# A change to a kernel

A Trainium2 kernel in Tile. Each change is traced through the code before it is run; then its result is given, and at the end why.

## The inputs

From the reference program:

~~~python
D_MODEL = 1024
BATCH = 1
SEQ = 256
DEPTH = 2
GRID_W = 64
NORM_EPS = 1e-6
NA_HEADS = 8
NA_HEAD_DIM = 64
NA_WIDTH = NA_HEADS * NA_HEAD_DIM
NA_KH_MAX = 8
NA_KW = 16
SSD_D_INNER = D_MODEL
SSD_HEAD_DIM = 64
SSD_HEADS = SSD_D_INNER // SSD_HEAD_DIM
SSD_GROUPS = 4
SSD_STATE = 128
SSD_CONV = 4
SSD_CHUNK = 128
SSD_CONV_DIM = SSD_D_INNER + 2 * SSD_GROUPS * SSD_STATE
DT_MIN = 0.001
DT_MAX = 0.1
EVEN_SPLITS = [NA_WIDTH, 2 * NA_WIDTH, 3 * NA_WIDTH,
               3 * NA_WIDTH + SSD_D_INNER,
               3 * NA_WIDTH + SSD_D_INNER + SSD_CONV_DIM]
EVEN_IN_WIDTH = 3 * NA_WIDTH + SSD_D_INNER + SSD_CONV_DIM + 2 * SSD_HEADS
EVEN_MIX_WIDTH = NA_WIDTH + SSD_D_INNER
GQA_HEADS = 16
GQA_KV_HEADS = 4
GQA_HEAD_DIM = 64
GQA_Q_WIDTH = GQA_HEADS * GQA_HEAD_DIM
GQA_KV_WIDTH = GQA_KV_HEADS * GQA_HEAD_DIM
ODD_IN_WIDTH = GQA_Q_WIDTH + 2 * GQA_KV_WIDTH
ROPE_THETA = 10000.0
Q_BLOCK = 128
FFN_HIDDEN = -(-8 * D_MODEL // (3 * 256)) * 256
N_ODD = DEPTH // 2
def setup_inputs(seed=0):
    out = dict(first_inputs(seed))
    for name, value in second_inputs(seed + 1).items():
        if name != "x":
            out[name + "_2"] = value
    return out
def setup_inputs(seed=0):
    import zlib
    import numpy as np
    out = dict(_drawn_inputs(seed))
    spreads = {}
    factors = {'na_q_norm': 8.0,
     'na_k_norm': 8.0,
     'na_rel_bias': 8.0,
     'ssd_conv_b': 4.103,
     'ssd_D': 6.524,
     'ssd_out_norm': 3.158,
     'odd_mix_norm': 8.0,
     'gqa_q_norm': 8.0,
     'gqa_k_norm': 8.0,
     'ffn_norm': 2.9,
     'g_attn_grp_2': 21.872,
     'g_pool_grp_2': 22.448,
     'g_ple_2': 20.202,
     'g_mix_pre_2': 8.0,
     'pool_scale_2': 8.0,
     'g_mix_post_2': 8.0,
     'g_ffn_pre_2': 8.0,
     'g_ffn_post_2': 8.0}
    for name, (base, spread) in spreads.items():
        noise = np.random.default_rng([zlib.crc32(name.encode()), seed]).standard_normal(out[name].shape)
        drawn = base * np.exp(spread * noise) if base else spread * noise
        out[name] = __import__('jax').numpy.asarray(drawn.astype(out[name].dtype))
    for name, factor in factors.items():
        out[name] = (out[name] * factor).astype(out[name].dtype)
    return out
~~~

## The kernel

This version passes the check below. Parts that the changes do not touch are left out, as marked.

~~~python
import math
from contextlib import ExitStack
import concourse.bass as bass
import concourse.tile as tile
from concourse import mybir
from concourse._compat import with_exitstack
F32 = mybir.dt.float32
F32R = mybir.dt.float32r
I32 = mybir.dt.int32
AF = mybir.ActivationFunctionType
ALU = mybir.AluOpType
AX = mybir.AxisListType
PSUM = bass.MemoryType.PSUM
P = 128
D = 1024
T = 256
NT = 2
# ... lines 18 to 35 left out
for _n, _w in (("dt_bias", 32), ("A_log", 32), ("D", 16), ("gq", 64), ("gk", 64), ("b_f", 8)):
# ... lines 37 to 41 left out
for _n, _w in (
    ("ident", 128), ("ones", 128), ("up", 128), ("lo", 128), ("sgt", 128), ("slt", 128),
# ... lines 44 to 49 left out
def model_kernel(ctx, tc, a, out, stop=None):
    nc = tc.nc
    vec, act, pe, gp = nc.vector, nc.scalar, nc.tensor, nc.gpsimd
# ... lines 53 to 64 left out
    def cc(name):
        return cst[:, CV[name][0]:CV[name][1]]
    def brow(name):
        return bv[:, BV[name][0]:BV[name][1]]
    ident = cc("ident")
    mhalf = cpool.tile([P, 16], F32, tag="mhalf", name="mhalf")
    gp.memset(mhalf, -0.5)
    def acc_tile(nm):
        return ps.tile([P, 512], F32, tag="acc", name=nm, bufs=4)
    def sc_tile(nm):
# ... lines 75 to 80 stand in the diff
        res = []
        for i in range(0, kn, 2):
            n = min(2, kn - i)
# ... lines 84 to 91 stand in the diff
    def mm3(acc, x2, w2, start, stop):
        pe.matmul(acc, lhsT=x2[0], rhs=w2[0], start=start, stop=False)
        pe.matmul(acc, lhsT=x2[0], rhs=w2[1], start=False, stop=False)
        pe.matmul(acc, lhsT=x2[1], rhs=w2[0], start=False, stop=stop)
    later = []
    def defer(n, fn):
        later.append([n, fn])
# ... lines 99 to 104 left out
    def flush():
        while later:
            tick()
    def run(gen, n=None):
        while n is None or n > 0:
# ... lines 110 to 113 left out
            if n is not None:
                n -= 1
    def gemm(src, K, xf, done, nm, touter=0, kfirst=0, klast=None, accs=None, cols=512, pre=None):
        klast = K if klast is None else klast
        if accs is None:
            accs = [acc_tile(f"acc_{nm}_{t}") for t in range(NT)]
# ... lines 120 to 126 stand in the diff
                    pend.append((k, ws[i]))
                    continue
                for t in range(NT):
                    mm3(accs[t][:, 0:cols], xf(k, t), ws[i], k == 0, k == K - 1)
                if k == K - 1:
# ... lines 132 to 135 left out
        if pend:
            for t in range(NT):
                for k, w in pend:
                    mm3(accs[t][:, 0:cols], xf(k, t), w, k == 0, k == K - 1)
# ... lines 140 to 142 left out
    def gp_rms(ss_ap, n, width, nm):
        ms = sm.tile([P, n], F32, tag="gms", name=f"ms_{nm}", bufs=4)
        r = sm.tile([P, n], F32, tag="gr", name=f"r_{nm}", bufs=8)
        gp.tensor_scalar(out=ms, in0=ss_ap, scalar1=1.0 / width, scalar2=EPS, op0=ALU.mult, op1=ALU.add)
        gp.tensor_tensor(out=r, in0=ms, in1=mhalf[:, 0:n], op=ALU.pow)
        return r
    def sqsum(src, acc_ap, nm):
        j = sm.tile([P, 512], F32, tag="junk", name=f"junk_{nm}", bufs=1)
        act.activation(j[:, 0:src.shape[-1]], src, AF.Square, accum_out=acc_ap)
    def softplus(v, n, nm):
# ... lines 153 to 157 left out
        vec.scalar_tensor_tensor(out=nv, in0=v, scalar=-1.0, in1=v, op0=ALU.mult, op1=ALU.min)
        act.activation(e, nv, AF.Exp)
        vec.tensor_scalar(out=z, in0=e, scalar1=2.0, scalar2=None, op0=ALU.add)
        vec.reciprocal(out=z, in_=z)
        vec.tensor_tensor(out=z, in0=z, in1=e, op=ALU.mult)
        vec.tensor_tensor(out=z2, in0=z, in1=z, op=ALU.mult)
        vec.tensor_scalar(out=q, in0=z2, scalar1=1.0 / 17.0, scalar2=None, op0=ALU.mult)
        for d in (15, 13, 11, 9, 7, 5, 3):
            vec.scalar_tensor_tensor(out=q, in0=q, scalar=1.0 / d, in1=z2, op0=ALU.add, op1=ALU.mult)
        vec.scalar_tensor_tensor(out=q, in0=q, scalar=1.0, in1=z, op0=ALU.add, op1=ALU.mult)
        vec.tensor_scalar(out=z2, in0=v, scalar1=0.0, scalar2=None, op0=ALU.max)
        vec.scalar_tensor_tensor(out=q, in0=q, scalar=2.0, in1=z2, op0=ALU.mult, op1=ALU.add)
        return q
    def split_T(src, t, dst, kbase, gname, g0, nm, n=4):
        tp = tp_tile(f"tp_{nm}")
        for j in range(n):
            pe.transpose(tp[:, j * P:(j + 1) * P], src[:, j * P:(j + 1) * P], ident)
        if gname is None:
            h = dst[0][:, t, kbase:kbase + n, :]
            l = dst[1][:, t, kbase:kbase + n, :]
            tv = tp[:, 0:n * P].rearrange("p (k c) -> p k c", k=n)
            act.copy(h, tv)
            vec.tensor_tensor(out=l, in0=tv, in1=h.bitcast(F32), op=ALU.subtract)
            return
        for j in range(n):
            tv = tp[:, j * P:(j + 1) * P]
            h = dst[0][:, t, kbase + j, :]
            l = dst[1][:, t, kbase + j, :]
            g = pcol(gname, g0 + j)
            act.activation(h, tv, AF.Copy, scale=g)
            vec.scalar_tensor_tensor(out=l, in0=tv, scalar=g, in1=h.bitcast(F32),
                                     op0=ALU.mult, op1=ALU.subtract)
    def xT_alloc(nm):
        return tuple(cpool.tile([P, NT, KD, P], F32R, tag=f"xT{s}", name=f"xT{s}_{nm}") for s in "hl")
    def xT_acc(xT):
        return lambda k, t: (xT[0][:, t, k, :], xT[1][:, t, k, :])
    class Prep:
        def __init__(self, gname, nm):
            self.g, self.nm = gname, nm
# ... lines 197 to 200 left out
        def half(self, n, t):
            xh = x[t][:, n * 512:(n + 1) * 512]
            split_T(xh, t, self.xT, 4 * n, self.g, 4 * n, f"{self.nm}_{n}_{t}")
            sqsum(xh, self.ss[t][:, n:n + 1], f"{self.nm}_{n}_{t}")
            self.cnt[t] += 1
            if self.cnt[t] == 2:
                s = sm.tile([P, 1], F32, tag="sst", name=f"sst_{self.nm}_{t}")
                gp.tensor_tensor(out=s, in0=self.ss[t][:, 0:1], in1=self.ss[t][:, 1:2], op=ALU.add)
                self.r[t] = gp_rms(s, 1, D, f"{self.nm}_{t}")
    def resid(n, t, acc):
        xh = x[t][:, n * 512:(n + 1) * 512]
        vec.tensor_tensor(out=xh, in0=acc, in1=xh, op=ALU.add)
    def ffn_up(pool, src, xT, r, nm, touter0=0):
        hT = []
        for c in range(FC):
            hh = pool.tile([P, NT, 2, P], F32R, tag=f"hh{c}", name=f"hh{c}_{nm}")
            hl = pool.tile([P, NT, 2, P], F32R, tag=f"hl{c}", name=f"hl{c}_{nm}")
            hT.append((hh, hl))
        rh, rc = [], []
        for t in range(NT):
            u = sm.tile([P, 1], F32, tag="rh", name=f"rh_{nm}_{t}", bufs=4)
            v = sm.tile([P, 1], F32, tag="rc", name=f"rc_{nm}_{t}", bufs=4)
            gp.tensor_scalar(out=u, in0=r[t], scalar1=0.5, scalar2=None, op0=ALU.mult)
            gp.tensor_tensor(out=v, in0=u, in1=r[t], op=ALU.mult)
            rh.append(u)
            rc.append(v)
        for c in range(FC):
            hids = [None, None]
            def done(t, acc, c=c, hids=hids):
                th = pool.tile([P, 256], F32, tag="th", name=f"th_{nm}_{c}_{t}", bufs=2)
                tg = pool.tile([P, 256], F32, tag="tg", name=f"tg_{nm}_{c}_{t}", bufs=2)
                hid = pool.tile([P, 256], F32, tag="hid", name=f"hid_{nm}_{c}_{t}", bufs=3)
                act.activation(th, acc[:, 0:256], AF.Tanh, scale=rh[t])
                vec.scalar_tensor_tensor(out=tg, in0=th, scalar=1.0, in1=acc[:, 0:256],
                                         op0=ALU.add, op1=ALU.mult)
# ... lines 236 to 238 left out
                if t == 1:
                    tp = tp_tile(f"tph_{nm}_{c}")
                    tv = tp.rearrange("p (t k c) -> p t k c", t=2, k=2)
                    for tt in range(NT):
                        for j in range(2):
                            pe.transpose(tv[:, tt, j, :], hids[tt][:, j * P:(j + 1) * P], ident)
                    act.copy(hT[c][0], tv)
                    vec.tensor_tensor(out=hT[c][1], in0=tv, in1=hT[c][0].bitcast(F32), op=ALU.subtract)
            run(gemm(src[c], KD, xT_acc(xT), done, f"{nm}u{c}", touter=touter0 if c == 0 else 0))
        return lambda k, t: (hT[k // 2][0][:, t, k % 2, :], hT[k // 2][1][:, t, k % 2, :])
    def attn_unit(pool, nm, qk, nk, bias, vf, oap, after=None):
# ... lines 250 to 252 left out
        def scores():
# ... lines 254 to 259 left out
            src = sv
            if bias is not None:
                vec.tensor_tensor(out=pvw, in0=sv, in1=bias(), op=ALU.add)
                src = pvw
            mx = sm.tile([P, 2], F32, tag="mx", name=f"mx_{nm}", bufs=4)
            su = sm.tile([P, 2], F32, tag="su", name=f"su_{nm}", bufs=4)
            vec.tensor_reduce(out=mx, in_=src, axis=AX.X, op=ALU.max, negate=True)
            for h in range(2):
                act.activation(pvw[:, h, :], src[:, h, :], AF.Exp, bias=mx[:, h:h + 1],
# ... lines 269 to 271 left out
        def transposes():
            tp = tp_tile(f"pt_{nm}")
            for i in range(n):
                pe.transpose(tp[:, i * P:(i + 1) * P], st["p"][:, i * P:(i + 1) * P], ident)
            pT = pool.tile([P, 512], F32, tag="pT", name=f"pT_{nm}", bufs=2)
            act.copy(pT[:, 0:n * P], tp[:, 0:n * P])
            st["pT"] = pT
        def values():
# ... lines 280 to 286 left out
            vec.tensor_tensor(out=oap, in0=ov, in1=st["su"].unsqueeze(2).to_broadcast([P, 2, 64]), op=ALU.mult)
            if after is not None:
# ... lines 289 to 303 left out
    with ExitStack() as ph:
        E = ph.enter_context(tc.tile_pool(name="E", bufs=1))
        h0 = cpool.tile([P, KD, T], F32R, tag="xTh", name="h0")
        l0 = cpool.tile([P, KD, T], F32R, tag="xTl", name="l0")
        nc.sync.dma_start(pv, a["pvec"])
        warm = sm.tile([P, 1], F32, tag="warm", name="warm", bufs=1)
        act.activation(warm, mhalf[:, 0:1], AF.Exp)
        xts = [E.tile([P, 4, T], F32, tag="xs", name=f"xt{i}", bufs=2) for i in range(2)]
# ... lines 312 to 319 stand in the diff
                vec.tensor_scalar(out=h0[:, k, :], in0=xt, scalar1=g, scalar2=None, op0=ALU.mult)
                vec.scalar_tensor_tensor(out=l0[:, k, :], in0=xt, scalar=g,
# ... lines 322 to 327 stand in the diff
        nc.sync.dma_start(bv, a["bvec"].partition_broadcast(P))
        ss = sm.tile([P, 2], F32, tag="ss0", name="ss_in")
        rbc = E.tile([P, T], F32, tag="rbc", name="rbc")
        rps = sc_tile("rps")
        r0, rh0 = [], []
        for t in range(NT):
            j = E.tile([P, D], F32, tag="cb3", name=f"xj{t}", bufs=3)
            act.activation(j, x[t], AF.Square, accum_out=ss[:, t:t + 1])
            r = gp_rms(ss[:, t:t + 1], 1, D, f"in{t}")
            r0.append(r)
# ... lines 338 to 347 stand in the diff
        gp.tensor_scalar(out=cb, in0=pv[:, PV["conv_b"][0]:PV["conv_b"][1]], scalar1=0.5, scalar2=None, op0=ALU.mult)
        xpads = []
        for i in range(3):
            xp = E.tile([P, 260], F32, tag=f"xp{i}", name=f"xp{i}")
            gp.memset(xp[:, 0:2], 0.0)
            gp.memset(xp[:, 258:260], 0.0)
            xpads.append(xp)
        bc = [E.tile([P, 2, T], F32, tag="bc", name=f"bc{i}", bufs=4) for i in range(4)]
        xs = [E.tile([P, D], F32, tag="xs", name=f"xs{t}", bufs=2) for t in range(NT)]
        def xbc_chunk(c):
            accs = [acc_tile(f"xbc{c}_{j}") for j in range(4)]
            for k0 in range(0, KD, 4):
                ws = wload(a["w_xbc"][c], k0, 4, f"xbc{c}")
                for i in range(4):
                    k = k0 + i
                    wh, wl = ws[i]
                    for j in range(4):
                        cs = slice(j * P, (j + 1) * P)
                        d = accs[j][:, 0:T]
                        pe.matmul(d, lhsT=wh[:, cs], rhs=h0[:, k, :], start=k == 0, stop=False)
                        pe.matmul(d, lhsT=wh[:, cs], rhs=l0[:, k, :], start=False, stop=False)
                        pe.matmul(d, lhsT=wl[:, cs], rhs=h0[:, k, :], start=False, stop=k == KD - 1)
# ... lines 370 to 373 left out
            for j in range(4):
                ch = c * 4 + j
                xp = xpads[j % 3]
                vec.tensor_tensor(out=xp[:, 2:258], in0=accs[j][:, 0:T], in1=rbc, op=ALU.mult)
# ... lines 378 to 384 stand in the diff
                if c >= 2:
                    dst = bc[(c - 2) * 2 + j // 2][:, j % 2, :]
                else:
                    dst = E.tile([P, T], F32, tag="xsT", name=f"xsT{ch}", bufs=4)
                    sT.append(dst)
                vec.scalar_tensor_tensor(out=dst, in0=th, scalar=1.0, in1=y, op0=ALU.add, op1=ALU.mult)
            if c < 2:
                for t in range(NT):
                    tp = tp_tile(f"txs{c}_{t}")
                    for j in range(4):
                        pe.transpose(tp[:, j * P:(j + 1) * P], sT[j][:, t * P:(t + 1) * P], ident)
                    act.copy(xs[t][:, c * 512:(c + 1) * 512], tp)
            tick()
            yield
        qkv = [[E.tile([P, 512], F32, tag="q2", name=f"qkv{c}_{t}", bufs=6) for t in range(NT)] for c in range(3)]
        def done_qk(c):
            def done(t, acc):
                s = qkv[c][t]
                act.activation(s, acc, AF.Copy, scale=r0[t])
                j = E.tile([P, 512], F32, tag="sp", name=f"qj{c}_{t}", bufs=3)
                act.activation(j, s, AF.Square)
                s8 = sm.tile([P, 8], F32, tag="s8", name=f"s8_{c}_{t}")
                vec.tensor_reduce(out=s8, in_=j.rearrange("p (h d) -> p h d", h=8), axis=AX.X, op=ALU.add)
                r8 = gp_rms(s8, 8, 64, f"qk{c}_{t}")
                sv = s.rearrange("p (h d) -> p h d", h=8)
                gp.tensor_tensor(out=sv, in0=sv, in1=r8.unsqueeze(2).to_broadcast([P, 8, 64]), op=ALU.mult)
            return done
        dv = sm.tile([P, NT, 2, 16], F32, tag="dv", name="dv", bufs=1)
        def done_v(i):
            def done(t, acc):
                act.activation(qkv[2][t][:, i * 256:(i + 1) * 256], acc[:, 0:256], AF.Copy, scale=r0[t])
                vec.scalar_tensor_tensor(out=dv[:, t, i, :], in0=acc[:, 256:272], scalar=r0[t],
                                         in1=brow("dt_bias")[:, i * 16:(i + 1) * 16], op0=ALU.mult, op1=ALU.add)
# ... lines 418 to 420 left out
        gp.tensor_scalar(out=gq8, in0=pcol("na_q", 0), scalar1=0.125, scalar2=None, op0=ALU.mult)
        def qk_T(c):
            halves = []
            for i in range(2):
                qt = E.tile([P, 2, T], F32, tag="y2", name=f"qkT{c}_{i}", bufs=4)
                tp = tp_tile(f"tqk{c}_{i}")
                tv = tp.rearrange("p (j t c) -> p j t c", j=2, t=2)
                for t in range(NT):
                    for j in range(2):
                        pe.transpose(tv[:, j, t, :], qkv[c][t][:, (2 * i + j) * P:(2 * i + j + 1) * P], ident)
                act.activation(qt, tp.rearrange("p (j s) -> p j s", j=2), AF.Copy,
                               scale=gq8 if c == 0 else pcol("na_k", 0))
# ... lines 433 to 438 stand in the diff
        run(xbc_chunk(3))
        run(gemm(a["w_vdt"][0], KD, x0, done_v(0), "ev0", cols=272))
        run(gemm(a["w_vdt"][1], KD, x0, done_v(1), "ev1", cols=272))
        qk_T(1)
# ... lines 443 to 450 left out
        for i, (m, t, d) in enumerate((("up", 1, 0), ("sgt", 0, 0), ("lo", 0, 1), ("slt", 1, 1))):
            pe.matmul(cps[:, i * 16:(i + 1) * 16], lhsT=cc(m), rhs=av[:, t, d, :], start=True, stop=True)
# ... lines 453 to 456 left out
        vec.tensor_tensor(out=wde[:, 0, :], in0=eac[:, 1, :], in1=dtv[:, 0, 0, :], op=ALU.mult)
        vec.tensor_tensor(out=wde[:, 1, :], in0=eac[:, 3, :], in1=dtv[:, 1, 1, :], op=ALU.mult)
        nao = [E.tile([P, 512], F32, tag=f"nao{t}", name=f"nao{t}") for t in range(NT)]
        mA = tuple(E.tile([P, NT, 4, P], F32R, tag=f"mA{s}", name=f"mA{s}") for s in "hl")
        def na_unit(t, pr):
            i, e = pr // 2, pr % 2
            def bias():
                b = E.tile([P, 2, T], F32, tag="am", name=f"nab{t}_{pr}", bufs=4)
                nc.sync.dma_start(b, a["na_bias"][t, pr])
                gp.tensor_tensor(out=b, in0=b, in1=cc("namask").unsqueeze(1).to_broadcast([P, 2, T]), op=ALU.add)
                return b
            def qk(h, acc):
                s = slice(e * 64, (e + 1) * 64)
                pe.matmul(acc, lhsT=qkT[0][i][s, h, t * P:(t + 1) * P], rhs=qkT[1][i][s, h, :], start=True, stop=True)
            return attn_unit(E, f"na{t}_{pr}", qk, T, bias,
                             lambda h, kt: qkv[2][kt].rearrange("p (j e d) -> p j e d", e=2, d=64)[:, 2 * i + h, e, :],
                             nao[t].rearrange("p (j e d) -> p j e d", e=2, d=64)[:, 2 * i:2 * i + 2, e, :],
                             after=(lambda: split_T(nao[t], t, mA, 0, None, 0, f"nao{t}")) if pr == 3 else None)
# ... lines 475 to 479 left out
        cbd = E.tile([P, NT, 4, P], F32, tag="cb3", name="cbd", bufs=3)
        cbo = E.tile([P, NT, 4, P], F32, tag="cb3", name="cbo", bufs=3)
        for s in range(NT):
            for gp2 in range(2):
# ... lines 484 to 488 left out
                gs = slice(2 * gp2, 2 * gp2 + 2)
                act.copy(cbd[:, s, gs, :], sv[:, :, s * P:(s + 1) * P])
                act.copy(cbo[:, s, gs, :], sv[:, :, (1 - s) * P:(2 - s) * P])
        ysb, ops, mB = {}, {}, []
        def ssd_unit(t, g):
            hf, gi = g // 2, g % 2
            hs = slice(8 * hf, 8 * hf + 8)
            cs = slice(512 * hf, 512 * hf + 512)
            so = 1 - t
            g4 = slice(4 * g, 4 * g + 4)
            st = {}
            def decays():
                sc = tp_tile(f"seg{t}_{g}")
                for d in range(2):
                    am = E.tile([P, 4, P], F32, tag="am", name=f"am{t}_{g}_{d}", bufs=4)
                    gp.tensor_tensor(out=am, in0=cc("up" if d == 0 else "lo").unsqueeze(1).to_broadcast([P, 4, P]),
                                     in1=av[:, t, d, g4].unsqueeze(2).to_broadcast([P, 4, P]), op=ALU.mult)
                    pe.matmul(sc, lhsT=cc("sgt" if d == 0 else "slt"), rhs=am.rearrange("p h l -> p (h l)"),
                              start=d == 0, stop=d == 1)
                dw = E.tile([P, 4, P], F32, tag="q2", name=f"dw{t}_{g}", bufs=6)
                gp.tensor_tensor(out=dw, in0=cc("lo").unsqueeze(1).to_broadcast([P, 4, P]),
                                 in1=dtv[:, t, 1, g4].unsqueeze(2).to_broadcast([P, 4, P]), op=ALU.mult)
                for h in range(4):
                    vec.scalar_tensor_tensor(out=dw[:, h, :], in0=cc("up"),
                                             scalar=dtv[:, t, 0, 4 * g + h:4 * g + h + 1],
                                             in1=dw[:, h, :], op0=ALU.mult, op1=ALU.add)
                m = E.tile([P, 4, P], F32, tag="sp", name=f"m{t}_{g}", bufs=3)
                act.activation(m, sc.rearrange("p (h l) -> p h l", h=4), AF.Exp)
                vec.tensor_tensor(out=m, in0=m, in1=dw, op=ALU.mult)
                vec.tensor_tensor(out=m, in0=m, in1=cbd[:, t, g, :].unsqueeze(1).to_broadcast([P, 4, P]), op=ALU.mult)
                if gi == 0:
                    we = E.tile([P, 8, 64], F32, tag="q2", name=f"xe_{t}_{hf}", bufs=6)
                    gp.tensor_tensor(out=we, in0=xs[so][:, cs].rearrange("p (h d) -> p h d", h=8),
                                     in1=wde[:, so, hs].unsqueeze(2).to_broadcast([P, 8, 64]), op=ALU.mult)
                    xD = E.tile([P, 8, 64], F32, tag="bc", name=f"xD_{t}_{hf}", bufs=4)
                    gp.tensor_tensor(out=xD, in0=xs[t][:, cs].rearrange("p (h d) -> p h d", h=8),
                                     in1=brow("D")[:, hs].unsqueeze(2).to_broadcast([P, 8, 64]), op=ALU.mult)
                    ops[t, hf] = (we, xD)
                st["m"] = m
            def products():
# ... lines 529 to 539 left out
                if gi == 1:
                    y = E.tile([P, 8, 64], F32, tag="y2", name=f"y_{t}_{hf}", bufs=4)
                    vec.tensor_tensor(out=y, in0=op.rearrange("p (h d) -> p h d", h=8),
                                      in1=ea[t][:, hs].unsqueeze(2).to_broadcast([P, 8, 64]), op=ALU.mult)
                    vec.tensor_tensor(out=y, in0=yp.rearrange("p (h d) -> p h d", h=8), in1=y, op=ALU.add)
                    vec.tensor_tensor(out=y, in0=y, in1=xD, op=ALU.add)
# ... lines 546 to 549 left out
        def done_z(c):
            def done(t, acc):
                zh = E.tile([P, 512], F32, tag="bc", name=f"zh{c}_{t}", bufs=4)
                tz = E.tile([P, 512], F32, tag="pT", name=f"tz{c}_{t}", bufs=2)
                act.activation(zh, acc, AF.Copy, scale=rh0[t])
                act.activation(tz, acc, AF.Tanh, scale=rh0[t])
                vec.scalar_tensor_tensor(out=zh, in0=tz, scalar=1.0, in1=zh, op0=ALU.add, op1=ALU.mult)
# ... lines 557 to 559 left out
        def gate(t, c):
            if (t, c) not in zg or isinstance(ysb.get((t, c), ()), tuple):
                return
            y = ysb[t, c]
            vec.tensor_tensor(out=y, in0=y, in1=zg[t, c], op=ALU.mult)
            s2 = sm.tile([P, 2], F32, tag="s2", name=f"s2_{c}_{t}")
# ... lines 566 to 571 stand in the diff
            if len(mB) == c:
                mB.append((E.tile([P, NT, 4, P], F32R, tag="mBh0", name=f"mBh{c}") if c == 0 else
# ... lines 574 to 579 stand in the diff
            for c in range(2):
                yield from gemm(a["w_qkz"][2 + c], KD, x0, done_z(c), f"z{c}")
        weave(ssd, zgen(), [2] * 8)
        mixs = [mA, mB[0], mB[1]]
        def mixf(k, t):
# ... lines 585 to 588 left out
        for k0, k1 in ((0, 4), (4, 8), (8, 12)):
            for n in range(2):
# ... lines 591 to 593 left out
                run(gemm(a["w_out_e"][n], 12, mixf, done, f"eo{n}", kfirst=k0, klast=k1, accs=accs[n]))
# ... lines 595 to 599 left out
    def w2_plain(src, hf, gname, nm):
        prep = Prep(gname, nm)
        for n in range(2):
# ... lines 603 to 605 left out
            run(gemm(src[n], FK, hf, done, f"{nm}d{n}"))
        return prep
    with tc.tile_pool(name="F0", bufs=1) as F:
# ... lines 609 to 612 left out
    with tc.tile_pool(name="O", bufs=1) as O:
        tabs = {}
        for nm in ("gq", "gk"):
            g = brow(nm)
            if nm == "gq":
                gs = O.tile([P, 64], F32, tag="gs", name="gs")
                gp.tensor_scalar(out=gs, in0=g, scalar1=0.125, scalar2=None, op0=ALU.mult)
                g = gs
            C = O.tile([P, NT, 64], F32, tag=f"C{nm}", name=f"C{nm}")
            S = O.tile([P, NT, 64], F32, tag=f"S{nm}", name=f"S{nm}")
            gp.tensor_tensor(out=C, in0=cc("cos").rearrange("p (t d) -> p t d", t=2),
                             in1=g.unsqueeze(1).to_broadcast([P, NT, 64]), op=ALU.mult)
            sv = cc("sin").rearrange("p (t d) -> p t d", t=2)
            for t in range(NT):
                for e in range(2):
                    gp.tensor_tensor(out=S[:, t, e::2], in0=sv[:, t, e::2], in1=g[:, 1 - e::2], op=ALU.mult)
            tabs[nm] = (C, S)
        def rope(src, nh, t, tab, nm):
            C, S = tabs[tab]
            j = O.tile([P, 512], F32, tag="rj", name=f"rj_{nm}", bufs=1)
            jv = j[:, 0:nh * 64].rearrange("p (h d) -> p h d", h=nh)
            act.activation(jv, src, AF.Square)
            s8 = sm.tile([P, nh], F32, tag="s8", name=f"s8_{nm}")
            vec.tensor_reduce(out=s8, in_=jv, axis=AX.X, op=ALU.add)
            r8 = gp_rms(s8, nh, 64, nm)
            q = O.tile([P, 512], F32, tag="rq", name=f"rq_{nm}", bufs=2)
            qv = q[:, 0:nh * 64].rearrange("p (h d) -> p h d", h=nh)
            tm = O.tile([P, 512], F32, tag="rt", name=f"rt_{nm}", bufs=2)
            tv = tm[:, 0:nh * 64].rearrange("p (h d) -> p h d", h=nh)
            gp.tensor_tensor(out=qv, in0=src, in1=C[:, t, :].unsqueeze(1).to_broadcast([P, nh, 64]), op=ALU.mult)
# ... lines 643 to 651 stand in the diff
        def done_kv(t, acc):
            ks = O.tile([P, 512], F32, tag="q2", name=f"kv{t}", bufs=4)
# ... lines 654 to 689 stand in the diff
                             after=(lambda: split_T(ot[t][:, c * 512:(c + 1) * 512], t, mo, 4 * c, None, 0,
                                                    f"ot{c}_{t}")) if pr % 4 == 3 else None)
        prep = Prep("g_ffn1", "f1")
        accs = [[acc_tile(f"oo{n}_{t}") for t in range(NT)] for n in range(2)]
        def ogen(k0):
            for n in range(2):
# ... lines 696 to 698 left out
                yield from gemm(a["w_out_o"][n], KD, xT_acc(mo), done, f"oo{n}", kfirst=k0, klast=k0 + 4, accs=accs[n])
# ... lines 700 to 705 left out
        for _ in range(4):
# ... lines 707 to 713 left out
    with tc.tile_pool(name="F1", bufs=1) as F:
# ... lines 715 to 718 left out
    LP = ctx.enter_context(tc.tile_pool(name="LP", bufs=1))
    eg = [LP.tile([P, D], F32, tag=f"eg{t}", name=f"eg{t}") for t in range(NT)]
    class Post:
# ... lines 722 to 725 left out
        def half(self, n, t, acc):
# ... lines 727 to 730 left out
            if (0, t) in self.tm and (1, t) in self.tm:
                s = sm.tile([P, 1], F32, tag="sst", name=f"sst_{self.nm}_{t}")
                gp.tensor_tensor(out=s, in0=self.ss[t][:, 0:1], in1=self.ss[t][:, 1:2], op=ALU.add)
                r = gp_rms(s, 1, D, f"{self.nm}_{t}")
                for m in range(2):
                    xh = x[t][:, m * 512:(m + 1) * 512]
                    vec.scalar_tensor_tensor(out=xh, in0=self.tm[m, t], scalar=r, in1=xh, op0=ALU.mult, op1=ALU.add)
# ... lines 738 to 741 left out
    def ppgen():
        pw = wload(a["pT"], 0, 2, "pT", 256)
        for n in range(2):
            def done(t, acc, n=n):
                sqsum(acc, ess[t][:, n:n + 1], f"e{n}_{t}")
                vec.tensor_tensor(out=eg[t][:, n * 512:(n + 1) * 512], in0=acc,
# ... lines 748 to 750 left out
        for t in range(NT):
            s = sm.tile([P, 1], F32, tag="sst", name=f"sse{t}")
            gp.tensor_tensor(out=s, in0=ess[t][:, 0:1], in1=ess[t][:, 1:2], op=ALU.add)
            r = gp_rms(s, 1, D, f"e{t}")
            vec.tensor_scalar(out=eg[t], in0=eg[t], scalar1=r, scalar2=0.5, op0=ALU.mult, op1=ALU.mult)
    gmp = LP.tile([P, D], F32, tag="gpost", name="gmp", bufs=1)
    nc.sync.dma_start(gmp, a["g_mix_post"].partition_broadcast(P))
    with tc.tile_pool(name="S", bufs=1) as S:
# ... lines 759 to 766 left out
        r8 = []
        for t in range(NT):
            v = sm.tile([P, 1], F32, tag="rc", name=f"r8_{t}", bufs=4)
            gp.tensor_scalar(out=v, in0=rr[t], scalar1=0.125, scalar2=None, op0=ALU.mult)
            r8.append(v)
        qa = [S.tile([P, 8, 66], F32, tag=f"qa{t}", name=f"qa{t}") for t in range(NT)]
        ka = [S.tile([P, 8, 66], F32, tag=f"ka{t}", name=f"ka{t}") for t in range(NT)]
        qaT = S.tile([P, 8, T], F32, tag="qaT", name="qaT")
        kaT = S.tile([P, 8, T], F32, tag="kaT", name="kaT")
        vs = [S.tile([P, 512], F32, tag=f"vs{t}", name=f"vs{t}") for t in range(NT)]
        fv = sm.tile([P, NT, 8], F32, tag="fv", name="fv", bufs=1)
        def done_qf(i):
            def done(t, acc):
                act.activation(qa[t][:, 4 * i:4 * i + 4, 0:64], acc[:, 0:256].rearrange("p (h d) -> p h d", h=4),
                               AF.Copy, scale=rr[t])
                vec.scalar_tensor_tensor(out=fv[:, t, 4 * i:4 * i + 4], in0=acc[:, 256:260], scalar=rr[t],
                                         in1=brow("b_f")[:, 4 * i:4 * i + 4], op0=ALU.mult, op1=ALU.add)
            return done
        def aug_T(c, t):
            aug, dT = (qa, qaT) if c == 0 else (ka, kaT)
            for i in range(2):
                tp = tp_tile(f"ta{c}_{t}_{i}")
                for j in range(4):
                    pe.transpose(tp[0:66, j * P:(j + 1) * P], aug[t][:, 4 * i + j, :], ident)
                act.copy(dT[0:66, 4 * i:4 * i + 4, t * P:(t + 1) * P],
                         tp[0:66, :].rearrange("p (j s) -> p j s", j=4))
        run(gemm(a["w_qf"][0], KD, xf, done_qf(0), "sq0", cols=260))
        run(gemm(a["w_qf"][1], KD, xf, done_qf(1), "sq1", cols=260))
        fn = sm.tile([P, NT * 8], F32, tag="fn", name="fn", bufs=1)
        vec.tensor_scalar(out=fn, in0=fv.rearrange("p t h -> p (t h)"), scalar1=-1.0, scalar2=None, op0=ALU.mult)
        sp = softplus(fn, NT * 8, "lf")
        cps = sc_tile("ccum")
        pe.matmul(cps[:, 0:8], lhsT=cc("up"), rhs=sp[:, 0:8], start=True, stop=True)
        pe.matmul(cps[:, 8:16], lhsT=cc("up"), rhs=sp[:, 8:16], start=True, stop=False)
        pe.matmul(cps[:, 8:16], lhsT=cc("ones"), rhs=sp[:, 0:8], start=False, stop=True)
        for t in range(NT):
            cv = cps[:, t * 8:(t + 1) * 8].unsqueeze(2)
            vec.tensor_scalar(out=qa[t][:, :, 64:65], in0=cv, scalar1=-1.0, scalar2=None, op0=ALU.mult)
            vec.tensor_copy(ka[t][:, :, 65:66], cv)
            gp.memset(qa[t][:, :, 65:66], 1.0)
            gp.memset(ka[t][:, :, 64:65], 1.0)
        def done_k(t, acc):
            act.activation(ka[t][:, :, 0:64], acc.rearrange("p (h d) -> p h d", h=8), AF.Copy, scale=r8[t])
# ... lines 810 to 813 left out
        us = [S.tile([P, 512], F32, tag=f"us{t}", name=f"us{t}") for t in range(NT)]
        run(gemm(a["w_kvu"][2], KD, xf, lambda t, acc: act.activation(us[t], acc, AF.Copy, scale=rr[t]), "su"))
        at = [S.tile([P, 512], F32, tag=f"qa{t}", name=f"at{t}") for t in range(NT)]
        m2 = [tuple(S.tile([P, NT, 4, P], F32R, tag=f"m2{s}{i}", name=f"m2{s}{i}") for s in "hl") for i in range(2)]
        def grp_norm(buf, t, i, gname, nm):
# ... lines 819 to 826 stand in the diff
            yv = yps.rearrange("p (g s) -> p g s", g=2)
            for gi in range(2):
                g = 2 * i + gi
                cs = slice(g * P, (g + 1) * P)
                pe.matmul(yv[:, gi, 0:P], lhsT=us[0][:, cs], rhs=band[:, g, 0:P], start=True, stop=True)
                pe.matmul(yv[:, gi, P:T], lhsT=us[0][:, cs], rhs=band[:, g, P:T], start=True, stop=False)
                pe.matmul(yv[:, gi, P:T], lhsT=us[1][:, cs], rhs=band[:, g, T:384], start=False, stop=True)
            act.copy(yT[:, 2 * i:2 * i + 2, :], yv)
# ... lines 835 to 841 left out
        def fa_unit(t, pr):
# ... lines 843 to 846 left out
            return attn_unit(S, f"fa{t}_{pr}", qk, nk,
                             lambda: cc("causal")[:, T - nk:T].unsqueeze(1).to_broadcast([P, 2, nk]),
# ... lines 849 to 854 left out
        def pool_first(k, t):
            m = m2[1 - k // 4]
# ... lines 857 to 859 left out
                yield from gemm(a["w_out2"][n], KD, pool_first, None, f"so{n}", kfirst=0, klast=4, accs=accs[n])
        fa = pipeline([fa_unit(t, pr) for t in range(NT) for pr in range(4)], (0, 2, 3))
        vg = gemm(a["w_kvu"][1], KD, xf, lambda t, acc: act.activation(vs[t], acc, AF.Copy, scale=rr[t]), "sv")
        run(vg, 4)
        for _ in range(3):
# ... lines 865 to 870 stand in the diff
                for i in range(4):
                    mm3(accs[n][t], pool_first(4 + i, t), wlast[n][i], False, i == 3)
                post.half(n, t, accs[n][t])
        run(ppgen())
    gfp = LP.tile([P, D], F32, tag="gpost", name="gfp", bufs=1)
    nc.sync.dma_start(gfp, a["g_ffn_post"].partition_broadcast(P))
    with tc.tile_pool(name="F2", bufs=1) as F:
        hf = ffn_up(F, a["w_gu2"], prep.xT, prep.r, "fc", touter0=8)
        xTl = xT_alloc("pg")
        def nxt(m, t):
            split_T(x[t][:, m * 512:(m + 1) * 512], t, xTl, 4 * m, None, 0, f"pg{m}_{t}")
            xh = x[t][:, m * 512:(m + 1) * 512]
            vec.tensor_tensor(out=xh, in0=xh, in1=eg[t][:, m * 512:(m + 1) * 512], op=ALU.add)
        post = Post(gfp, nxt, "fpost")
        for n in range(2):
            run(gemm(a["w_dn2"][n], FK, hf, lambda t, acc, n=n: post.half(n, t, acc), f"fd{n}", touter=0 if n == 0 else 6))
# ... lines 887 to 898 stand in the diff
    f = np.float32
    i = {k: np.asarray(v) for k, v in inputs.items()}
    ca = np.ascontiguousarray
    o = {}
# ... lines 903 to 909 left out
    def pvec(v):
        return v.reshape(-1, P).T
    x = i["x"][0]
    o["x"] = ca(x.reshape(NT, P, D))
    o["xT"] = ca(x.reshape(T, KD, P).transpose(2, 1, 0))
    cw = i["ssd_conv_w"][0]
    o["pvec"] = ca(np.concatenate(
# ... lines 917 to 919 left out
        + [pvec(cw[k]) for k in range(4)] + [pvec(i["ssd_conv_b"][0])]
# ... lines 921 to 930 left out
    tok = np.arange(T)
# ... lines 932 to 936 left out
    o["consts"] = ca(np.concatenate(
        [np.eye(P), np.ones((P, P)), r[:, None] <= r[None, :], r[:, None] >= r[None, :],
# ... lines 939 to 941 left out
    for g, w in enumerate((2, 4, 8, 16)):
        s, t = tok[:, None], tok[None, :]
        m = np.where((s <= t) & (s > t - w), 1.0 / np.minimum(t + 1, w), 0.0) - (s == t)
        band[:, g, 0:T] = m[0:P]
        band[:, g, T:] = m[P:, P:]
# ... lines 947 to 951 left out
    o["na_bias"] = ca(nb.reshape(2, 2, 2, NT, P, T).transpose(3, 0, 2, 4, 1, 5).reshape(NT, 4, P, 2, T))
    w = i["even_w_in"][0]
    o["w_qkz"] = chunks(np.concatenate([w[:, 0:1024], w[:, 1536:2560]], axis=1))
# ... lines 955 to 973 left out
    o["pT"] = ca(i["p_2"][0, 0].reshape(T, 2, P).transpose(2, 1, 0))
# ... lines 975 to 980 left out
def kernel(**inputs):
# ... lines 982 to 996 left out
    return _np.asarray(r.results[0]["out_0_dram"]).reshape(1, T, D)
~~~

## The check

Each version is built for the chip and then run in the instruction-level simulator with its race detector on. The run must end, and the outputs must be finite and agree with the reference within bounds. A version can fail by a data race, a semaphore race, a deadlock, NaN or inf, wrong values, a read of memory that it has not written, or a refusal by the build. The simulator fills memory that was never written with NaN and refuses most reads of bytes that still belong to an earlier tile. Tile gives a tile its slot at its first write; tiles of one tag take their slots in the order in which the code first writes them, while other ready work may be reordered; a deadlock over slots is found when the kernel is built.

## Change 1, to the kernel above

~~~diff
--- before.py
+++ after.py
@@ -75,6 +75,7 @@
         return ps.tile([P, 512], F32, tag="sc", name=nm, bufs=2)
     def tp_tile(nm):
         return ps.tile([P, 512], F32, tag="tp", name=nm, bufs=2)
+    share = [0, 0]
     def wload(src, k0, kn, nm, cols=512):
         raw = wraw.tile([P, 4, 512], F32, tag="raw", name=f"raw_{nm}_{k0}")
         nc.sync.dma_start(raw[:, 0:kn, 0:cols], src[:, k0:k0 + kn, :])
@@ -84,8 +85,13 @@
             wh = wsp.tile([P, 2, 512], F32R, tag="wh", name=f"wh_{nm}_{k0 + i}")
             wl = wsp.tile([P, 2, 512], F32R, tag="wl", name=f"wl_{nm}_{k0 + i}")
             act.copy(wh[:, 0:n, 0:cols], raw[:, i:i + n, 0:cols])
-            vec.tensor_tensor(out=wl[:, 0:n, 0:cols], in0=raw[:, i:i + n, 0:cols],
-                              in1=wh[:, 0:n, 0:cols].bitcast(F32), op=ALU.subtract)
+            share[0] += 1
+            if share[1] and share[0] % share[1] == 0:
+                gp.scalar_tensor_tensor(out=wl[:, 0:n, 0:cols], in0=raw[:, i:i + n, 0:cols], scalar=1.0,
+                                        in1=wh[:, 0:n, 0:cols].bitcast(F32), op0=ALU.mult, op1=ALU.subtract)
+            else:
+                vec.tensor_tensor(out=wl[:, 0:n, 0:cols], in0=raw[:, i:i + n, 0:cols],
+                                  in1=wh[:, 0:n, 0:cols].bitcast(F32), op=ALU.subtract)
             for j in range(n):
                 res.append((wh[:, j, 0:cols], wl[:, j, 0:cols]))
         return res
@@ -120,7 +126,7 @@
         pend = []
         for k0 in range(kfirst, klast, 4):
             kn = min(4, klast - k0)
-            ws = pre if pre is not None and k0 == 0 else wload(src, k0, kn, nm, cols)
+            ws = pre[k0:k0 + kn] if pre is not None else wload(src, k0, kn, nm, cols)
             for i in range(kn):
                 k = k0 + i
                 if klast == K and k >= K - touter:
@@ -312,8 +318,10 @@
         ws_q = []
         for i in range(4):
             nc.sync.dma_start(xts[i // 2][:, 2 * (i % 2):2 * (i % 2) + 2], a["xT"][:, 2 * i:2 * i + 2])
-            if i < 2:
-                ws_q += wload(a["w_qkz"][0], 2 * i, 2, "e0")
+            if i == 0:
+                ws_q += wload(a["w_qkz"][0], 0, 1, "e0") + wload(a["w_qkz"][0], 1, 1, "e0")
+            elif i == 1:
+                ws_q += wload(a["w_qkz"][0], 2, 2, "e0")
             for k in (2 * i, 2 * i + 1):
                 xt = xts[k // 4][:, k % 4, :]
                 g = pcol("g_even", k)
@@ -322,6 +330,7 @@
                                          in1=h0[:, k, :].bitcast(F32), op0=ALU.mult, op1=ALU.subtract)
         def x0(k, t):
             return (h0[:, k, t * P:(t + 1) * P], l0[:, k, t * P:(t + 1) * P])
+        ws_q += wload(a["w_qkz"][0], 4, 4, "e0")
         for t in range(NT):
             nc.sync.dma_start(x[t], a["x"][t])
         nc.sync.dma_start(cst, a["consts"])
@@ -338,10 +347,13 @@
             u = sm.tile([P, 1], F32, tag="rh0", name=f"rh0_{t}")
             gp.tensor_scalar(out=u, in0=r, scalar1=0.5, scalar2=None, op0=ALU.mult)
             rh0.append(u)
-            dg = E.tile([P, P], F32, tag="cy", name=f"dg{t}", bufs=2)
-            vec.tensor_scalar(out=dg, in0=ident, scalar1=r, scalar2=None, op0=ALU.mult)
-            pe.matmul(rps[:, t * P:(t + 1) * P], lhsT=cc("ones"), rhs=dg, start=True, stop=True)
-        act.copy(rbc, rps[:, 0:T])
+        def bcast_r():
+            for t in range(NT):
+                dg = E.tile([P, P], F32, tag="cy", name=f"dg{t}", bufs=2)
+                vec.tensor_scalar(out=dg, in0=ident, scalar1=r0[t], scalar2=None, op0=ALU.mult)
+                pe.matmul(rps[:, t * P:(t + 1) * P], lhsT=cc("ones"), rhs=dg, start=True, stop=True)
+            act.copy(rbc, rps[:, 0:T])
+        defer(8, bcast_r)
         cw = sm.tile([P, 64], F32, tag="cw", name="cw", bufs=1)
         cb = sm.tile([P, 16], F32, tag="cb", name="cb", bufs=1)
         gp.tensor_scalar(out=cw, in0=pv[:, PV["conv_w"][0]:PV["conv_w"][1]], scalar1=0.5, scalar2=None, op0=ALU.mult)
@@ -378,7 +390,7 @@
                 y = E.tile([P, T], F32, tag="cy", name=f"cy{ch}", bufs=2)
                 act.activation(y, xp[:, 0:T], AF.Identity, scale=cw[:, ch:ch + 1], bias=cb[:, ch:ch + 1])
                 for k in range(1, 4):
-                    vec.scalar_tensor_tensor(out=y, in0=xp[:, k:k + T], scalar=cw[:, k * 16 + ch:k * 16 + ch + 1],
+                    (gp if False else vec).scalar_tensor_tensor(out=y, in0=xp[:, k:k + T], scalar=cw[:, k * 16 + ch:k * 16 + ch + 1],
                                              in1=y, op0=ALU.mult, op1=ALU.add)
                 th = E.tile([P, T], F32, tag="cth", name=f"cth{ch}", bufs=2)
                 act.activation(th, y, AF.Tanh)
@@ -433,6 +445,7 @@
                 halves.append(qt)
             qkT.append(halves)
         run(gemm(a["w_qkz"][0], KD, x0, done_qk(0), "e0", pre=ws_q))
+        share[1] = 0
         run(xbc_chunk(2))
         run(gemm(a["w_qkz"][1], KD, x0, done_qk(1), "e1"))
         qk_T(0)
@@ -566,6 +579,8 @@
             for i in range(2):
                 sqsum(y[:, i * 256:(i + 1) * 256], s2[:, i:i + 1], f"g{c}_{t}_{i}")
             r2 = gp_rms(s2, 2, 256, f"g{c}_{t}")
+            defer(2, lambda: gate2(y, r2, t, c))
+        def gate2(y, r2, t, c):
             for i in range(2):
                 vec.tensor_scalar(out=y[:, i * 256:(i + 1) * 256], in0=y[:, i * 256:(i + 1) * 256],
                                   scalar1=r2[:, i:i + 1], scalar2=None, op0=ALU.mult)
@@ -574,6 +589,7 @@
                            E.tile([P, NT, 4, P], F32R, tag="xs", name=f"mBh{c}", bufs=2),
                            E.tile([P, NT, 4, P], F32R, tag="cb3", name=f"mBl{c}", bufs=3)))
             split_T(y, t, mB[c], 0, "g_ssd", 4 * c, f"y{c}_{t}")
+        share[1] = 0
         ssd = pipeline([ssd_unit(t, g) for t, g in ((0, 0), (0, 1), (1, 0), (1, 1), (0, 2), (0, 3), (1, 2), (1, 3))],
                        (0, 2))
         def zgen():
@@ -643,9 +659,8 @@
             for e in range(2):
                 vec.tensor_tensor(out=tv[:, :, e::2], in0=src[:, :, 1 - e::2],
                                   in1=S[:, t, e::2].unsqueeze(1).to_broadcast([P, nh, 32]), op=ALU.mult)
-            vec.tensor_tensor(out=qv, in0=qv, in1=tv, op=ALU.add)
-            return q, qv, r8.unsqueeze(2).to_broadcast([P, nh, 64])
-        kT = O.tile([P, 4, T], F32, tag="kT", name="kT")
+            return q, qv, tv, r8.unsqueeze(2).to_broadcast([P, nh, 64])
+        kS = [O.tile([P, 4, T], F32R, tag=f"k{s}", name=f"k{s}") for s in "hl"]
         vv = [None, None]
         rr = prep.r
         xf = xT_acc(prep.xT)
@@ -654,36 +669,50 @@
             act.activation(ks, acc, AF.Copy, scale=rr[t])
             vv[t] = ks
             kd = O.tile([P, 4, 2, 64], F32, tag="kd", name=f"kd{t}", bufs=2)
-            q, qv, r8 = rope(ks[:, 0:256].rearrange("p (h d) -> p h d", h=4), 4, t, "gk", f"k{t}")
-            for e in range(2):
-                vec.tensor_tensor(out=kd[:, :, e, :], in0=qv, in1=r8, op=ALU.mult)
+            q, qv, tv, r8 = rope(ks[:, 0:256].rearrange("p (h d) -> p h d", h=4), 4, t, "gk", f"k{t}")
+            def mid():
+                vec.tensor_tensor(out=qv, in0=qv, in1=tv, op=ALU.add)
+                for e in range(2):
+                    vec.tensor_tensor(out=kd[:, :, e, :], in0=qv, in1=r8, op=ALU.mult)
+                defer(1, fin)
             def fin():
                 tp = tp_tile(f"tk{t}")
                 for g in range(4):
                     pe.transpose(tp[:, g * P:(g + 1) * P], kd[:, g, :, :].rearrange("p e d -> p (e d)"), ident)
-                act.copy(kT[:, :, t * P:(t + 1) * P], tp.rearrange("p (g s) -> p g s", g=4))
-            defer(4, fin)
-        qT = [O.tile([P, NT, 4, P], F32, tag=f"qT{c}", name=f"qT{c}") for c in range(2)]
+                tv = tp.rearrange("p (g s) -> p g s", g=4)
+                kh, kl = (k[:, :, t * P:(t + 1) * P] for k in kS)
+                act.copy(kh, tv)
+                vec.tensor_tensor(out=kl, in0=tv, in1=kh.bitcast(F32), op=ALU.subtract)
+            defer(3, mid)
+        qS = [[O.tile([P, NT, 4, P], F32R, tag=f"qS{c}{e}", name=f"qS{c}{e}") for e in range(2)] for c in range(2)]
         def done_q(c):
             def done(t, acc):
                 qs = O.tile([P, 512], F32, tag="q2", name=f"q{c}_{t}", bufs=4)
                 act.activation(qs, acc, AF.Copy, scale=rr[t])
-                q, qv, r8 = rope(qs.rearrange("p (h d) -> p h d", h=8), 8, t, "gq", f"q{c}_{t}")
-                vec.tensor_tensor(out=qv, in0=qv, in1=r8, op=ALU.mult)
+                q, qv, tv, r8 = rope(qs.rearrange("p (h d) -> p h d", h=8), 8, t, "gq", f"q{c}_{t}")
+                def mid():
+                    vec.tensor_tensor(out=qv, in0=qv, in1=tv, op=ALU.add)
+                    vec.tensor_tensor(out=qv, in0=qv, in1=r8, op=ALU.mult)
+                    defer(1, fin)
                 def fin():
                     tp = tp_tile(f"tq{c}_{t}")
                     for j in range(4):
                         pe.transpose(tp[:, j * P:(j + 1) * P], q[:, j * P:(j + 1) * P], ident)
-                    act.copy(qT[c][:, t, :, :], tp.rearrange("p (j s) -> p j s", j=4))
-                defer(4 + t, fin)
+                    tv = tp.rearrange("p (j s) -> p j s", j=4)
+                    for e in range(2):
+                        hi, lo = slice(e * 64, e * 64 + 64), slice(64 - e * 64, 128 - e * 64)
+                        act.copy(qS[c][e][hi, t], tv[hi])
+                        vec.tensor_tensor(out=qS[c][e][lo, t], in0=tv[hi], in1=qS[c][e][hi, t].bitcast(F32),
+                                          op=ALU.subtract)
+                defer(3 + t, mid)
             return done
         ot = [O.tile([P, D], F32, tag=f"ot{t}", name=f"ot{t}") for t in range(NT)]
         mo = tuple(O.tile([P, NT, KD, P], F32R, tag=f"mo{s}", name=f"mo{s}") for s in "hl")
         def ga_unit(c, t, pr):
             i, e = pr // 2, pr % 2
             def qk(h, acc):
-                s = slice(e * 64, (e + 1) * 64)
-                pe.matmul(acc, lhsT=qT[c][s, t, 2 * (i % 2) + h, :], rhs=kT[s, i, :], start=True, stop=True)
+                for j in range(2):
+                    pe.matmul(acc, lhsT=qS[c][e][:, t, 2 * (i % 2) + h, :], rhs=kS[j][:, i, :], start=j == 0, stop=j == 1)
             return attn_unit(O, f"ga{t}_{pr}", qk, T, None,
                              lambda h, kt: vv[kt][:, 256 + i * 64:256 + (i + 1) * 64],
                              ot[t].rearrange("p (j e d) -> p j e d", e=2, d=64)[:, 2 * i:2 * i + 2, e, :],
@@ -819,8 +848,10 @@
             s1 = sm.tile([P, 1], F32, tag="sst", name=f"s1_{nm}")
             sqsum(buf, s1, nm)
             r = gp_rms(s1, 1, 512, nm)
-            vec.tensor_scalar(out=buf, in0=buf, scalar1=r, scalar2=None, op0=ALU.mult)
-            split_T(buf, t, m2[i], 0, gname, 0, nm)
+            def fin():
+                vec.tensor_scalar(out=buf, in0=buf, scalar1=r, scalar2=None, op0=ALU.mult)
+                split_T(buf, t, m2[i], 0, gname, 0, nm)
+            defer(2, fin)
         yT = S.tile([P, 4, T], F32, tag="yT", name="yT")
         for i in range(2):
             yps = sc_tile(f"yps{i}")
@@ -865,6 +896,7 @@
             run(fa, 1)
             run(vg, 2)
         weave(fa, sogen(), [1] * 8)
+        flush()
         wlast = [wload(a["w_out2"][n], 4, 4, f"so{n}_a") for n in range(2)]
         for t in range(NT):
             for n in range(2):
@@ -887,12 +919,14 @@
     with tc.tile_pool(name="G", bufs=1) as G:
         for n in range(2):
             def done(t, acc, n=n):
-                s = slice(n * 512, (n + 1) * 512)
-                th = G.tile([P, 512], F32, tag="gth", name=f"gth{n}_{t}", bufs=2)
-                act.activation(th, acc, AF.Tanh, scale=0.5)
-                vec.tensor_tensor(out=th, in0=th, in1=eg[t][:, s], op=ALU.mult)
-                vec.tensor_tensor(out=th, in0=th, in1=x[t][:, s], op=ALU.add)
-                nc.sync.dma_start(out[t][:, s], th)
+                w = 512 if n == 0 else 256
+                for c in range(0, 512, w):
+                    cs = slice(n * 512 + c, n * 512 + c + w)
+                    th = G.tile([P, 512], F32, tag="gth", name=f"gth{n}_{t}_{c}", bufs=3)[:, 0:w]
+                    act.activation(th, acc[:, c:c + w], AF.Tanh, scale=0.5)
+                    vec.tensor_tensor(out=th, in0=th, in1=eg[t][:, cs], op=ALU.mult)
+                    vec.tensor_tensor(out=th, in0=th, in1=x[t][:, cs], op=ALU.add)
+                    nc.sync.dma_start(out[t][:, cs], th)
             run(gemm(a["w_plegate"][n], KD, xT_acc(xTl), done, f"pg{n}", touter=8 if n == 0 else 4))
 def _layout(inputs):
     import numpy as np
~~~

### Trace

1. The hunks, in order.
- `share` and `wload`: a counter, plus a GpSimd form of the `wl` subtraction.
- `gemm`: `pre[k0:k0 + kn]` replaces the use of `pre` for k0 == 0 only.
- Prologue: `ws_q` is loaded as 1+1+2 chunks, then 4 more (tags raw, wh, wl).
- `bcast_r`: the writes of `dg`, `rps` and `rbc` are deferred by 8.
- Conv: `(gp if False else vec)`. Two lines set `share[1] = 0`.
- `gate2`: the scaling, the `mB` allocation and `split_T` are deferred by 2.
- `rope` returns `tv` before the add; `mid` and `fin` are chained; `kT` becomes `kS` (2 tiles), `qT` becomes `qS` (4 tiles).
- `ga_unit`: two accumulating matmuls per head.
- `grp_norm` defers its tail by 2; a `flush()` follows the fa weave.
- Final `done`: halves of 256 for n == 1, with gth at bufs=3.

2. Can the GpSimd branch run? `share = [0, 0]`, and both later assignments store 0. `if share[1] and ...` is always false, so the vector subtraction is still issued. `(gp if False else vec)` is vec. Both close here.

3. Does `pre` match its chunks? i == 0 appends chunks 0 and 1, i == 1 appends 2 and 3, and the new load appends 4 to 7. The length is 8, so `pre[0:4]` and `pre[4:8]` are k = 0..7. With kn=1, `range(0, 1, 2)` gives one trip with n=1, writing and reading only `wh[:, 0:1]`. The other `gemm` calls printed pass no `pre`. Names run e0_0, e0_1, e0_2, e0_4, e0_6, with no repeat.

4. Could five live wh tiles form a slot cycle? Their count of buffers is not printed. If a slot were short, the fifth write would wait for e0's first matmuls. Those need `h0`, `l0` and the earlier pairs, all written earlier in the code, and `acc` tiles. None needs the fifth wh, so no cycle closes.

5. Is `rbc` written before `xbc_chunk(2)` reads it? Its readers are `in1=rbc` after the whole k loop of xbc. The body of `tick` and the tick sites in `gemm` are left out. The printed call counts indicate one yield per k: `weave(ssd, zgen(), [2] * 8)` gives 16 steps for two gemms of K=8, and `[1] * 8` fits two partial gemms of four chunks. With a tick beside each yield, `run(gemm(... "e0"))` gives 8 ticks and `bcast_r` fires at the end of e0, ahead of xbc. `rps` is still the first sc tile written, and the `dg` tiles still precede `cy8` in tag cy. The left-out tick lines carry a residual risk.

6. `gate2`: is `mB[1]` present at `mixs = [mA, mB[0], mB[1]]`? The pipeline has 8 units with offset 2, so ssd steps are 0..9. Products of (0,1) run at step 3, of (1,1) at 5, of (0,3) at 7, of (1,3) at 9. z for c=0 finishes after 8 gemm steps, beside step 3; z for c=1 beside step 7. The c=0 gates have many gemm ticks left. The gate of (0,1) is queued around step 7 with count 2, leaving steps 8 and 9. If `pipeline` or `weave` ticks per step, `gate2` creates `mB[1]` in time. If not, the list lookup fails at build. Those lines (290 to 303) are left out, so this stays open and is not a finding.

7. The last gate, (t=1, c=1), can fire inside the eo gemms. `mixs` holds the tile objects, and the `mB[1]` chunks are k 8..11. The ranges (0,4) and (4,8) over two n give 16 chunks of matmuls before the first read, so two ticks fit. `lambda: gate2(y, r2, t, c)` captures locals of one `gate` call, so there is no late binding. `len(mB) == c` needs a c=0 gate first, which the steps above give.

8. Slots around `gate2`: `mBh1` takes an xs slot. The last printed xs readers are the `we` and `xD` products of unit (1,2), at step 6. A later first write of `mBh1` only eases this. In cb3 the sequence is xj0, xj1, cbd, cbo, mBl0, mBl1 over 3 slots; the fifth follows the early xj tiles, and the sixth follows cbd, last read in the decays of unit (1,3). This closes.

9. Rope timing: kv queues `mid` at 3, then `fin` at 1, a total of 4, as before. q gives 3+t+1 = 4+t, as before. Tags rq and rt have bufs=2; rt now stays live until `mid`, and rq until `mid` for k and until `fin` for q. The next done is 8 chunks later, so the next first write of rq or rt comes after both `mid` reads. `tv` inside `fin` is local to `fin`, while `mid` reads the rope's `tv`. `fin` is defined before `mid` is ever called. The gr tag has 8 buffers: prep's 2, k's 2 and q's 4 make 8.

10. `qS` coverage: for e=0, act writes partitions 0..63 and vec writes 64..127 from `tv[0:64]`. For e=1 the halves swap. Every partition of each of the four tiles is written for t=0 and t=1. The vector op has one PSUM input and one SBUF input, both starting at `hi`. Its output starts at 0 or 64, another quadrant. The Trainium skill's hang rule needs two SBUF tensor inputs in different quadrants ("Two Vector instructions with no wait between them" in the VectorE page), which is not this case; a shifted output is only held. Outputs are 4-byte and in SBUF.

11. Matmul algebra: `kd` repeats each key head in both halves, so `kS[j][:, i, :]` is (k; k). The stationary operand is (qh; ql) in some order. j=0 gives (qh+ql)·kh and j=1 adds (qh+ql)·kl, which is the full product. Column 2*(i%2)+h and half e are as before. Both operands are F32R, written by rounding instructions with F32R outputs.

12. Does head 1's start clear head 0's bits mid-group? `acc` for both heads looks to share one sc bank. The Trainium skill on PSUM says a second `first_mm` clears the first group's bits over the bank. In code order h=0 finishes j=1 before h=1 starts. Could h=1, j=0 overtake because `kl` is late? Both write one tile, and same-bank accesses of one tensor keep order. Clearing bits leaves finished data, so the group is safe.

13. Space: kT goes 4 to 8 KiB and qT 8 to 16 KiB, so pool O grows 12 KiB. The O tags printed sum to roughly 80 KiB, against more than 90 KiB for E (q2 12, cb3 12, xs 8, bc 8, y2 8, am 8, mA 8, and others), and E does not overlap O. The full total cannot be formed, but E bounds it.

14. `grp_norm`: the pooled half m2[1] is queued before `run(vg, 4)`, giving 4 ticks before sogen reads `pool_first` k 0..3. The attention half's last norm is run at the latest by the new `flush()`, before `pool_first(4 + i, t)`. The lines that allocate pool buffers are left out.

15. Final `done`: n=0 has one slice of 512; n=1 has c=0 and c=256, covering 512..767 and 768..1023. `acc[:, c:c + w]` matches `cs`. The three gth slots rotate behind output DMAs.

16. No printed line gives a certain fault. The riskiest new access is the `qS` pair, closed by the `hi` and `lo` slices that fill all 128 partitions. The open doubts are the tick counts behind `rbc` and `mB[1]`, where the offsets 8 and 2 agree with the call counts. The forecast is a pass, with those unseen helpers as the main risk.

Verdict before the run: it passes the check (chance of passing: 76 in 100).

### Result

The version passed the check.

## Why change 1 passed

A near version was refused by the build:

~~~text
ValueError: I-389: Engine Pool is invalid for TensorScalarPtr instruction. Must be DVE. A scalar_tensor_tensor runs only on the Vector engine (DVE), and the compiler refuses the program. Use nc.vector.scalar_tensor_tensor
  line 1016, in kernel: model_kernel(tc, args, res)
  line 446, in model_kernel: run(xbc_chunk(2))
  line 117, in run: next(gen)
  line 390, in xbc_chunk: (gp if j in (1,3) else vec).scalar_tensor_tensor(out=y, in0=xp[:, k:k + T], scalar=cw[:, k * 16 + ch:k * 16 + ch + 1],
~~~

From that version to this one (the hunks that bear on the fault; 8 others are left out):

~~~diff
--- before.py
+++ after.py
@@ -388,5 +391,5 @@
                 act.activation(y, xp[:, 0:T], AF.Identity, scale=cw[:, ch:ch + 1], bias=cb[:, ch:ch + 1])
                 for k in range(1, 4):
-                    (gp if j in (1,3) else vec).scalar_tensor_tensor(out=y, in0=xp[:, k:k + T], scalar=cw[:, k * 16 + ch:k * 16 + ch + 1],
+                    (gp if False else vec).scalar_tensor_tensor(out=y, in0=xp[:, k:k + T], scalar=cw[:, k * 16 + ch:k * 16 + ch + 1],
                                              in1=y, op0=ALU.mult, op1=ALU.add)
                 th = E.tile([P, T], F32, tag="cth", name=f"cth{ch}", bufs=2)
@@ -520,5 +523,5 @@
                                  in1=dtv[:, t, 1, g4].unsqueeze(2).to_broadcast([P, 4, P]), op=ALU.mult)
                 for h in range(4):
-                    gp.scalar_tensor_tensor(out=dw[:, h, :], in0=cc("up"),
+                    vec.scalar_tensor_tensor(out=dw[:, h, :], in0=cc("up"),
                                              scalar=dtv[:, t, 0, 4 * g + h:4 * g + h + 1],
                                              in1=dw[:, h, :], op0=ALU.mult, op1=ALU.add)
~~~

The easiest place to break was the new Pool form of `scalar_tensor_tensor`. The near version was refused in `xbc_chunk`, at `(gp if j in (1,3) else vec).scalar_tensor_tensor(...)`. With `j` in `range(4)`, that line picks Pool for j = 1 and 3. The rule comes from the message: "A scalar_tensor_tensor runs only on the Vector engine (DVE)".

This version writes `(gp if False else vec)`, so the three taps of that loop (k = 1 to 3) go to Vector; the k = 0 tap is an `act.activation`. The near version also had `gp.scalar_tensor_tensor(out=dw[:, h, :], ...)`. That is the same illegal pair of engine and instruction, but the message does not reach it. Here it is `vec.scalar_tensor_tensor`.

A third Pool form still stands in `wload`. It is issued only under `if share[1] and share[0] % share[1] == 0`. `share = [0, 0]` and both `share[1] = 0` lines keep the condition false, so no such instruction is built. A nonzero `share[1]` would likely meet the same refusal (not run).

The rest of the change holds on the printed lines. `pre[k0:k0 + kn]` covers the eight loaded chunks. The `hi` and `lo` slices of `qS` fill all 128 partitions. Against `kd`, which repeats each head, the two matmuls give (qh + ql)·kh plus (qh + ql)·kl.

On a chip. No chip run of this version is shown, and a pass in the simulator leaves that open.

The trace in hindsight. The forecast was right. Step 2 decided it: the constant conditions leave no Pool `scalar_tensor_tensor`. It did not state that the form is illegal, and step 16 ranked `qS` as the riskiest access instead.

Step 9 is false in "The next done is 8 chunks later": t = 0 and t = 1 both finish at `k == K - 1`, so one gemm fills both slots, and only the next pair is 8 chunks on.

Step 14 is false in "giving 4 ticks": the three `run(vg, 2)` calls come before sogen too, so on one tick per chunk the K = 8 gemm gives 8.

Step 12 holds: between these TensorE accesses to one PSUM bank of one tile Tile keeps queue order, so head 1's start is not queued before head 0's j = 1 matmul.

Steps 5, 6, 7, 9 and 14 rest on left-out tick lines, and step 4 on an unprinted buffer count. The pass settles that `rbc` and `mB[1]` are ready in time and that space suffices.

To carry over. When a change adds a Pool path for an elementwise instruction, check that Pool may run that instruction at all; if not, evaluate each Python condition in front of it, since only an instruction that is issued can be refused.
